# Two transformer blocks with mixed attention branches, pooling and gated feed-forward layers

A Trainium2 kernel in raw Bass, and a series of changes to it. Each change is traced through the code, then its result is given.

`build_chunks` lists the weight chunks in the order in which they are multiplied, and `build_plan` lays out a sequence of named steps for each engine. `mm(c)` adds the two matmul parts of a chunk, and it calls `hook` between them and after the evacuation steps; each `hook` places `k` stages, one by default, of every chain of side work queued in `side`. A step adds one to its engine's counter (`pe_done`, `act_done`, `dve_done`, `pool_done`), and `at(name, ...)` is the count that another engine awaits. `run` issues one engine's steps in plan order, and every engine except PE also waits for its own earlier steps, apart from the `hi` and `lo` steps. Weights are split into high and low parts in a ring of three slots, and the eight PSUM banks are handed on through `take`, which records the last reader of each.

## The inputs

The reference program's inputs, by name, type and shape:

~~~text
x: float32 [1, 256, 1024]
mem: float32 [1, 256, 1024]
norm_mix: float32 [1, 1024]
w_in: float32 [1, 1024, 8204]
fox_fbias: float32 [1, 4]
fox_qnorm: float32 [1, 128]
fox_knorm: float32 [1, 128]
gdn_conv: float32 [1, 4, 1536]
gdn_a_log: float32 [1, 4]
gdn_dt_bias: float32 [1, 4]
gdn_onorm: float32 [1, 128]
gate_bias: float32 [1, 3072]
w_oa: float32 [1, 512, 1024]
w_ob: float32 [1, 512, 1024]
w_oc: float32 [1, 512, 1024]
w_out: float32 [1, 1024, 1024]
norm_xq: float32 [1, 1024]
norm_mem: float32 [1, 1024]
w_mq: float32 [1, 1024, 512]
w_mkv: float32 [1, 1024, 1024]
mq_norm: float32 [1, 128]
mk_norm: float32 [1, 128]
w_mo: float32 [1, 512, 1024]
norm_ffn: float32 [1, 1024]
w_up: float32 [1, 1024, 5632]
ffn_conv: float32 [1, 3, 5632]
ffn_conv_b: float32 [1, 5632]
w_down: float32 [1, 2816, 1024]
mem_2: float32 [1, 256, 1024]
ffn1_pre_g_2: float32 [1, 1024]
ffn1_w_gate_2: float32 [1, 1024, 2816]
ffn1_w_up_2: float32 [1, 1024, 2816]
ffn1_w_down_2: float32 [1, 2816, 1024]
ffn1_post_g_2: float32 [1, 1024]
mix_pre_g_2: float32 [1, 1024]
w_in_2: float32 [1, 1024, 2048]
pool_w_2: float32 [1, 4, 128, 128]
pool_scale_2: float32 [1, 512]
w_out_2: float32 [1, 1024, 1024]
mix_post_g_2: float32 [1, 1024]
xa_pre_g_2: float32 [1, 1024]
mem_g_2: float32 [1, 1024]
xa_wq_2: float32 [1, 1024, 1024]
xa_wkv_2: float32 [1, 1024, 2048]
xa_wo_2: float32 [1, 1024, 1024]
xa_post_g_2: float32 [1, 1024]
ffn2_pre_g_2: float32 [1, 1024]
ffn2_w_gate_2: float32 [1, 1024, 2816]
ffn2_w_up_2: float32 [1, 1024, 2816]
ffn2_w_down_2: float32 [1, 2816, 1024]
ffn2_post_g_2: float32 [1, 1024]
~~~

## The kernel

This version passes the check below. Parts that the changes do not touch are left out, as marked.

~~~python
from contextlib import ExitStack
import numpy as np
import concourse.bass as bass
from concourse import mybir
F32 = mybir.dt.float32
F32R = mybir.dt.float32r
ALU = mybir.AluOpType
ACT = mybir.ActivationFunctionType
AX_X = mybir.AxisListType.X
P = 128
T = 256
NT = T // P
D = 1024
KD = D // P
HD = 128
NH = 4
DFF = 2816
KF = DFF // P
EPS = 1e-6
NEG = -1e30
CH = 64
RING = 3
LEAD = 2
FQ, FK, FV, FF = 0, 512, 1024, 1536
GQ = 1540
GB = GQ + 3 * 512
GA = GB + 4
GZ = GA + 4
SQ = GZ + 512
SK, SV = SQ + 512, SQ + 1024
GATES = SQ + 3 * 512
# ... lines 32 to 45 left out
class Plan:
    def __init__(self):
        self.steps, self.number, self.engine = [], {}, {}
        self.count = {"pe": 0, "act": 0, "dve": 0, "pool": 0}
        self.chunks, self.bank_read, self.bank_wait, self.ready, self.fresh = [], {}, {}, {}, {}
    def add(self, engine, name, *args):
        self.count[engine] += 1
        self.steps.append((engine, name, args))
        self.number[(name, *args)] = self.count[engine]
        self.engine[name] = engine
    def take(self, user, banks, reader):
        self.bank_wait[user] = [r for r in dict.fromkeys(self.bank_read.get(b) for b in banks) if r]
        for b in banks:
            self.bank_read[b] = reader
def build_chunks(w):
    out = []
    def kpn(a):
        return a.rearrange("(k p) n -> p k n", p=P)
    def cols(name, c0, x, banks, evac, **k):
        out.append(dict(kind="A", srcs=[((0, 256), kpn(w[name][:, c0:c0 + 256]))], x=x, banks=banks, evac=evac, **k))
    def vals(name, c0, x, evac, **k):
        for half in range(2):
            out.append(dict(kind="V", half=half, srcs=[((0, 512), kpn(w[name][512 * half:512 * half + 512, c0:c0 + 512]))],
                            x=x, banks=(2, 3), evac=evac if half else None, **k))
    def rows(name, n, x, evac):
        for j in range(n):
            out.append(dict(kind="R", j=j, last=j == n - 1, srcs=[((0, 1024), kpn(w[name][256 * j:256 * j + 256, :]))],
                            x=x, banks=(4, 5, 6, 7), evac=evac if j == n - 1 else None, name=name))
# ... lines 74 to 102 left out
    for i in range(2):
        cols("w_mkv", 256 * i, "m1", (i,), "copy", to="mk", i=i)
    for i in range(2):
        cols("w_mq", 256 * i, "x", (i,), "copy", to="mq", i=i)
    vals("w_mkv", 512, "m1", "vcopy", to="mv")
    def xa_k(i):
        cols("xa_wkv_2", 256 * i, "m2", (i % 2,), "copy", to="xk", i=i)
    def xa_v(i):
        vals("xa_wkv_2", 1024 + 512 * i, "m2", "vcopy", to="xv%d" % i)
    xa_k(0)
    xa_k(1)
    rows("w_mo", 2, "ym", "resid")
    xa_k(2)
    def ffn(f, gate, up, down, c_up):
        for i in range(KF // 2):
            b = 2 * ((KF // 2 - 1 - i) % 4)
            cols(gate, 256 * i, "x", (b,), None, f=f, i=i, part="gate")
            cols(up, c_up + 256 * i, "x", (b + 1,), "ffn", f=f, i=i, part="up")
        rows(down, KF // 2, "h%d" % f, "resid" if f == 0 else "post")
    ffn(0, "w_up", "w_up", "w_down", DFF)
    xa_k(3)
    ffn(1, "ffn1_w_gate_2", "ffn1_w_up_2", "ffn1_w_down_2", 0)
    xa_v(0)
    win = "w_in_2"
    vals(win, 1024, "x", "vcopy", to="bv")
    for n, i in enumerate((0, 2, 1, 3)):
        cols(win, 256 * i, "x", (n % 2,), "copy", to="qk", i=i)
    for i in range(2):
        cols(win, 1536 + 256 * i, "x", (i % 2,), "copy", to="pin", i=i)
    rows("w_out_2", 4, "y5", "post")
    xa_v(1)
    for i in range(4):
        cols("xa_wq_2", 256 * i, "x", (i % 2,), "copy", to="xq", i=i)
    rows("xa_wo_2", 4, "y5", "post")
    ffn(2, "ffn2_w_gate_2", "ffn2_w_up_2", "ffn2_w_down_2", 0)
    for c in out:
        c.setdefault("name", "")
    return out
def build_plan(chunks):
    pl = Plan()
    pl.chunks = chunks
    n = len(chunks)
    side, late = [], []
    ready = {f"y{br}": [("yl", br)] for br in range(3)}
    ready["ym"] = [("ol", "mem", 2), ("ol", "mem", 3)]
    def hook(k=1):
        for chain in list(side):
            for _ in range(k):
                if chain:
                    for s in chain.pop(0):
                        place(s)
        side[:] = [chain for chain in side if chain]
    def place(s):
        if callable(s):
# ... lines 157 to 159 left out
    def drain():
        while side:
            hook()
    def split(c):
        if c < n:
            pl.add("act", "hi", c)
            pl.add("dve", "lo", c)
    def mm(c, k=1):
        ch = chunks[c]
        if ch["x"][0] == "h":
            pl.ready[c] = [("fl", int(ch["x"][1]), ch["j"])]
        elif ch["x"] in ("x", "m1", "m2"):
            pl.ready[c], pl.fresh[c] = [], ready[ch["x"]]
            if ch["kind"] != "V" or ch["half"]:
                ready[ch["x"]] = None
        else:
            pl.ready[c] = ready[ch["x"]]
        split(c + LEAD)
        ev = ch["evac"]
        end = {"conv": ("cv_add", c), "copy": ("copy", c), "vcopy": ("copy", c), "gz": ("copy", c), "gate": ("copy", c),
               "rows": ("rows0",), "gated": ("gated", c), "resid": ("resid", c), "post": ("post2", c)}
        if ch["kind"] in "AOS":
            if "f" in ch:
                reader = ("cd", ch["i"]) if ch["f"] == 0 else ("fm" if ch["part"] == "up" else "fs", ch["f"], ch["i"])
            else:
                reader = end[ev]
            pl.take(("mm", c, 0), ch["banks"], reader)
        elif ch["kind"] == "V" and ch["half"] == 0:
            pl.take(("mm", c, 0), ch["banks"], ("copy", c + 1))
        elif ch["kind"] == "R" and ch["j"] == 0:
            e = c
            while not chunks[e]["last"]:
                e += 1
            pl.take(("mm", c, 0), ch["banks"], end[chunks[e]["evac"]][:1] + (e, 1))
        for s in late:
            pl.add(*s)
        late.clear()
        pl.add("pe", "mm", c, 0)
        hook(k)
        pl.add("pe", "mm", c, 1)
        if ev == "rows":
            pl.add("dve", "rows0")
        elif ev == "conv":
            pl.add("act", "cv_mul", c)
            pl.add("dve", "cv_add", c)
            late.append(("act", "cv_silu", c))
        elif ev in ("copy", "vcopy", "gz", "gate"):
            pl.add("act", "copy", c)
        elif ev == "gated":
            pl.add("dve", "gated", c)
        elif ev == "resid":
            for t in range(NT):
                pl.add("dve", "resid", c, t)
        elif ev == "post":
            pl.add("act", "post1", c)
            for t in range(NT):
                pl.add("dve", "post2", c, t)
        elif ev == "ffn":
            f, i = ch["f"], ch["i"]
            if f == 0:
                pl.add("act", "ca", i)
                pl.add("dve", "cd", i)
            rest = [("act", "fs", f, i), ("dve", "fm", f, i), ("act", "fh", f, i), ("dve", "fl", f, i)]
            if f == 0:
                late.extend(rest)
            else:
                for s in rest:
                    pl.add(*s)
        hook(k)
    def norm(name, into="x"):
        norm_scale(name)
        norm_turn(name, into)
    def norm_scale(name):
        for t in range(NT):
            pl.add("act", "ns", name, t)
        pl.add("act", "nr", name)
        for t in range(NT):
            pl.add("dve", "nd", name, t)
    def norm_turn(name, into):
        for j in range(4):
            pl.take(("nt", name, j), (j,), ("nl", name, j))
            pl.add("pe", "nt", name, j)
            pl.add("act", "nh", name, j)
            pl.add("dve", "nl", name, j)
        ready[into] = ("nl", name)
    def hn(job):
        return [[("act", "hn_sq", job), ("pe", "hn_sum", job), ("act", "hn_r", job), ("dve", "hn_mul", job)]]
    def gdn(t):
        c = [[("pe", "g_dec", t), ("dve", "g_mask", t), ("act", "g_exp", t)],
             [("pe", "g_kk", t), ("dve", "g_m", t), ("pool", "g_eye", t)],
             [("pe", "g_turn", t), ("act", "g_kb", t), ("dve", "g_vb", t)]]
        c += [[("pool", "l_mask", t, 0), ("pe", "l_u", t, 0), ("dve", "l_upd", t, 0)]]
        for l in range(1, 6):
            c += [[("pool", "l_mask", t, l), ("pe", "l_u", t, l), ("act", "l_uc", t, l)],
                  [("pe", "l_x", t, l), ("dve", "l_upd", t, l)]]
        c += [[("pe", "g_uw", t), ("dve", "g_u", t), ("act", "g_w", t)],
              [("pe", "g_bc", t), ("act", "g_egc", t), ("dve", "g_qg", t)]]
# ... lines 257 to 259 left out
        return c
    def attend(kind, h):
        lane = kind, h
        return [[("pe", "sc", *lane), ("dve", "sm", *lane), ("act", "ex", *lane), ("dve", "pn", *lane)],
                [("pe", "pt", *lane), ("act", "pc", *lane)],
                [("pe", "pv", *lane), ("act", "oc", *lane)] + ([] if kind == "fox" else [("dve", "ol", *lane)])]
    def stick(h):
        return [[("pe", "z_s", h), ("act", "z_e", h), ("dve", "z_lk", h)],
                [("pe", "z_rc", h), ("dve", "z_w", h), ("act", "z_x", h)],
                [("pe", "z_o", h), ("act", "z_oc", h)]]
# ... lines 270 to 301 left out
    for h in range(NH):
        b += attend("fox", h)
    if not any(chain is b for chain in side):
        side.append(b)
    for _ in range(6):
        mm(c)
        c += 1
    for h in range(NH):
        b += stick(h)
    if not any(chain is b for chain in side):
        side.append(b)
    for _ in range(2):
        mm(c)
        c += 1
    pl.add("act", "gzs")
    for _ in range(12):
        mm(c)
        c += 1
    while b:
        hook(1)
    for br in (2, 0):
        pl.add("act", "yh", br)
        pl.add("dve", "yl", br)
        if br == 2:
            pl.add("act", "gsig")
        for _ in range(2):
            mm(c)
            c += 1
    drain()
    pl.add("act", "yh", 1)
    pl.add("dve", "yl", 1)
    for _ in range(2):
        mm(c)
        c += 1
    for q in range(4):
        pl.add("dve", "mix", q)
        pl.add("act", "mixh", q)
        pl.add("dve", "mixl", q)
    ready["x"] = ("mixl",)
    pl.add("pool", "mem_load")
    mm(c)
    mm(c + 1)
    mm(c + 2)
    norm_scale("norm_mem")
    mm(c + 3)
    norm_turn("norm_mem", "m1")
    c += 4
    mm(c)
    mm(c + 1)
    c += 2
    norm("norm_xq")
    for j in ("mk0", "mk1"):
        side.append(hn(j))
    pl.add("pool", "mem2_load")
    for _ in range(2):
        mm(c)
        c += 1
    drain()
    side.append(hn("mq0") + hn("mq1"))
    mm(c)
    mm(c + 1)
    c += 2
    drain()
    norm("mem_g_2", "m2")
    for lane in range(2):
        side.append(attend("mem", lane) + attend("mem", lane + 2))
    mm(c)
    mm(c + 1)
# ... lines 370 to 375 left out
    c += 1
    norm("norm_ffn")
    pl.add("pool", "gain_load", 0)
    for _ in range(KF + KF // 2):
# ... lines 380 to 383 left out
    c += 1
    norm("ffn1_pre_g_2")
    for _ in range(KF + KF // 2):
        mm(c)
        c += 1
    pl.add("act", "tables", "mix")
    mm(c)
    mm(c + 1)
    c += 2
    pl.add("pool", "gain_load", 1)
    norm("mix_pre_g_2")
    pl.add("pool", "pool_tables")
    for _ in range(4):
        mm(c)
        c += 1
    for lane in range(2):
        side.append(sum((attend("moba", h) for h in range(lane, 8, 2)), []))
    for _ in range(4):
        mm(c)
        c += 1
    for g in range(4):
        pl.add("dve", "pl_win", g)
        hook()
    drain()
    for g in range(4):
        pl.add("pe", "pl_mm", g)
        pl.add("act", "pl_h", g)
        pl.add("dve", "pl_l", g)
    ready["y5"] = [("ol", "moba", 6), ("ol", "moba", 7), ("pl_l", 3)]
    for _ in range(4):
        mm(c)
        c += 1
    mm(c)
    mm(c + 1)
    c += 2
    pl.add("pool", "gain_load", 2)
    norm("xa_pre_g_2")
    for i in range(4):
        mm(c)
        c += 1
        if i < 2:
            side.append(attend("xa", i) + attend("xa", i + 2))
    drain()
    ready["y5"] = [("ol", "xa", 2), ("ol", "xa", 3)]
    for _ in range(4):
        mm(c)
        c += 1
    pl.add("pool", "gain_load", 3)
    norm("ffn2_pre_g_2")
    for _ in range(KF + KF // 2):
        mm(c)
# ... lines 435 to 437 left out
def two_blocks_kernel(nc, w, out):
# ... lines 439 to 441 left out
    with ExitStack() as fixed:
        def sb(name, shape, dt=F32, stack=fixed):
            return stack.enter_context(nc.sbuf_tensor(name, shape, dt))
# ... lines 445 to 526 left out
        CA = [sb(f"CA{i}", [P, 2, 512], stack=r3) for i in range(2)]
        SG = [sb(f"SG{i}", [P, 512], stack=r3) for i in range(2)]
# ... lines 529 to 543 left out
        banks = fixed.enter_context(nc.psum_tensor("banks", [P, 8, 512], F32))
        def bank(i):
            return banks[:, i, :]
        def sem(name):
            return fixed.enter_context(nc.semaphore(name))
        pe_done, act_done, dve_done, pool_done = (sem(s) for s in ("pe_done", "act_done", "dve_done", "pool_done"))
        DONE = {"pe": pe_done, "act": act_done, "dve": dve_done, "pool": pool_done}
# ... lines 551 to 554 left out
        def at(name, *args):
            return plan.number[(name, *args)]
# ... lines 557 to 560 left out
        N_PAR = 2
        LOG_EXP = "natural_log_exp_and_others"
        last = {ch["name"]: c for c, ch in enumerate(chunks) if ch["kind"] == "R"}
        LAST_ROWS = {"norm_xq": last["w_out"], "norm_ffn": last["w_mo"], "ffn1_pre_g_2": last["w_down"],
                     "mix_pre_g_2": last["ffn1_w_down_2"], "xa_pre_g_2": last["w_out_2"], "ffn2_pre_g_2": last["xa_wo_2"]}
        NORM_BEFORE = {"norm_xq": "norm_mem", "mem_g_2": "norm_xq", "norm_ffn": "mem_g_2", "ffn1_pre_g_2": "norm_ffn"}
        LAST_NORM = {last["ffn1_w_down_2"]: "ffn1_pre_g_2", last["w_out_2"]: "mix_pre_g_2", last["xa_wo_2"]: "xa_pre_g_2",
                     last["ffn2_w_down_2"]: "ffn2_pre_g_2"}
        POSTS = [c for c, ch in enumerate(chunks) if ch["evac"] == "post"]
        def width(ch):
            return {"A": 256, "S": 256, "V": 512, "O": 512, "R": 1024}[ch["kind"]]
        def chunk_of(to, i):
            return max(c for c, ch in enumerate(chunks)
                       if (ch.get("to") == to or ch["evac"] == to) and (i is None or ch.get("i") == i))
        def pair(f, i):
            cg, cu = (c for c, ch in enumerate(chunks) if ch.get("f") == f and ch.get("i") == i)
            return cg, cu
        def run(e, engine, steps):
            n = 0
            for eng, name, args in plan.steps:
                if eng != engine:
                    continue
                if n and engine != "pe" and name not in ("hi", "lo"):
                    e.wait_ge(DONE[engine], n)
                steps[name](*args)
                n += 1
        def gate_row(i):
            return gates[0:4, i, :]
# ... lines 589 to 594 left out
        XHL = {"x": (xh, xl), "m1": (mh, ml), "m2": (m2h, m2l), "ym": (y2h, y2l), "y5": (y5h, y5l),
# ... lines 596 to 598 left out
        NORM = {"norm_mix": (x, xh, xl), "norm_xq": (x, xh, xl), "norm_ffn": (x, xh, xl), "norm_mem": (memx, mh, ml),
                "ffn1_pre_g_2": (x, xh, xl), "mix_pre_g_2": (x, xh, xl), "xa_pre_g_2": (x, xh, xl),
                "ffn2_pre_g_2": (x, xh, xl), "mem_g_2": (memx, m2h, m2l)}
        TO = {"fq": fq_, "fk": fk_, "sq": sq_, "sk": sk_, "mk": mk_, "mq": mq_, "qk": qk_, "xk": xk_, "xq": qk_,
              "pin": pin, "fv": fv_, "sv": sv_, "mv": mv_, "bv": bv_, "xv0": xv_[:, :, 0:512], "xv1": xv_[:, :, 512:1024]}
        def pcolumn(name, i=0):
            return pcol[:, COL[name] + i:COL[name] + i + 1]
        HN = {}
# ... lines 607 to 615 left out
        HN_BEFORE = {}
        for jobs in (("gq0", "gk0", "gq1", "gk1", "go0", "go1"), ("fq0", "fq1", "fk0", "fk1"), ("mk0", "mk1", "mq0", "mq1")):
            HN_BEFORE |= dict(zip(jobs[1:], jobs))
        FACTOR = {"fox": 1.0, "mem": float(HD) ** -0.5, "moba": 64.0 ** -0.5, "xa": 256.0 ** -0.5}
        SLOPE = [2.0 ** (-(h + 1)) for h in range(8)]
        def lane(kind, h):
            l = 1 if kind == "fox" else h % 2
            s, pt = {"fox": (S1, PT1), "mem": (S2[l], PT2[l])}.get(kind, (S5[l], PT5[l]))
            return s, pt, 4 + 2 * l, 5 + 2 * l, nmx[l], rsm[l], rrc[l]
        def before(kind, h):
            d = 1 if kind == "fox" else 2
            return h - d if h >= d else None
        def values(kind, h):
            return {"fox": lambda: fv_[:, :, h * HD:(h + 1) * HD], "mem": lambda: mv_[:, :, h * HD:(h + 1) * HD],
                    "moba": lambda: bv_[:, :, h * 64:(h + 1) * 64], "xa": lambda: xv_[:, :, h * 256:(h + 1) * 256]}[kind]()
        def mat(t):
            return t[:, :].rearrange("p (a b) -> p a b", a=2) if len(t.shape) == 2 else t.rearrange("p h t -> p (h t)").rearrange("p (a b) -> p a b", a=2)
        def per_head(t):
            return t.rearrange("p (h e) -> p h e", h=NH)
        def flat(t):
            return t.rearrange("p a b -> p (a b)") if len(t.shape) == 3 else t
# ... lines 637 to 655 left out
        def _(pool):
            linked = [0]
            def link(ins):
                linked[0] += 1
                ins.then_inc(pool_link, 1)
                pool.wait_ge(pool_link, linked[0])
            def select(outp, inp, pattern, base, cm, fill, op=ALU.is_ge):
                return pool.affine_select(out=outp, in_=inp, pattern=pattern, compare_op=op, fill=fill,
                                          base=base, channel_multiplier=cm)
            def consts():
                link(pool.memset(ident[:, :], 0.0))
                link(select(ident[:, :], ident[:, :], [[-1, P]], 0, 1, 1.0, ALU.not_equal))
                link(pool.memset(ones[:, :], 1.0))
                pool.memset(eps, EPS).then_inc(pool_done, 1)
            def consts2():
                link(pool.memset(sel[:, :, :], 0.0))
# ... lines 672 to 686 left out
                for l in range(6):
# ... lines 688 to 694 left out
                    small_block = big
                ins.then_inc(pool_done, 1)
            def g_eye(t):
                if t:
                    pool.wait_ge(dve_done, at("r_s", 0, 1))
                    pool.wait_ge(pe_done, at("g_uw", 0))
                eye = ident[:, :].unsqueeze(1).to_broadcast([P, NH, P])
                pool.tensor_copy(gX[:, :, :], eye)
                pool.tensor_copy(gY[:, :, :], eye).then_inc(pool_done, 1)
            def l_mask(t, l):
                pool.wait_ge(dve_done, at("g_m", t))
                if l >= 2:
                    pool.wait_ge(pe_done, at("l_u", t, l - 2))
                    if l == 2:
                        pool.wait_ge(dve_done, at("l_upd", t, 0))
                elif t:
                    pool.wait_ge(dve_done, at("r_s", 0, 1))
                pool.tensor_tensor(gMs[l % 2][:, :, :], gM[:, :, :], lev[:, l, :].unsqueeze(1).to_broadcast([P, NH, P]),
                                   ALU.mult).then_inc(pool_done, 1)
            def mem_load():
                pool.wait_ge(dve_done, at("mixl", 3))
                pool.dma_start(memx[:, :, :], w["mem"].rearrange("(t p) d -> p t d", p=P)).then_inc(mem_in, 16)
                pool.memset(small[:, 60:61], 0.0).then_inc(pool_done, 1)
            def gain_load(i):
                if i:
# ... lines 720 to 723 left out
                pool.dma_start(gain[:, :], w[name].to_broadcast([P, D])).then_inc(gains_in, 16)
                pool.memset(small[:, 61:62], 0.0).then_inc(pool_done, 1)
            def mem2_load():
                pool.wait_ge(dve_done, at("nd", "norm_mem", 1))
                pool.dma_start(memx[:, :, :], w["mem_2"].rearrange("(t p) d -> p t d", p=P)).then_inc(mem2_in, 16)
                pool.memset(small[:, 62:63], 0.0).then_inc(pool_done, 1)
            def pool_tables():
                pool.wait_ge(dve_done, at("nl", "mix_pre_g_2", 3))
                pool.dma_start(poolw[:, :, :], w["pool_w_2"].rearrange("(g c) d -> c g d", c=P)).then_inc(pw_in, 16)
                link(pool.iota(dist[:, :, :], [[P, NT], [-1, T]], 0, 1, allow_small_or_imprecise_dtypes=True))
                link(select(dist[:, :, :], dist[:, :, :], [[P, NT], [-1, T]], 0, 1, -NEG))
                link(pool.iota(rcnt[:, :, 0:16], [[0, 4], [1, 16]], 1, 0, allow_small_or_imprecise_dtypes=True))
                for g in range(4):
                    pool.memset(rcnt[:, g, 16:T], 1.0 / (2 << g))
                    ins = pool.tensor_scalar(rcnt[:, g, 0:16], rcnt[:, g, 0:16], float(2 << g), None, ALU.min)
                ins.then_inc(pool_done, 1)
            run(pool, "pool", locals())
        @block.tensor
        def _(pe):
            def params():
                pe.wait_ge(par_in, 16 * N_PAR)
                pe.wait_ge(pool_done, at("consts"))
                for j in range(3):
                    ins = pe.transpose(bank(4)[:, j * P:(j + 1) * P], prow[:, j, :], ident[:, :])
                ins.then_inc(pe_done, 1)
            def mm(c, part):
                ch = chunks[c]
                slot, (Xh, Xl), b = c % RING, XHL[ch["x"]], ch["banks"]
                if part == 0:
                    pe.wait_ge(dve_done, at("lo", c))
                    for step in plan.ready[c]:
                        pe.wait_ge(DONE[plan.engine[step[0]]], at(*step))
                    for step in plan.bank_wait.get(("mm", c, 0), []):
                        pe.wait_ge(DONE[plan.engine[step[0]]], at(*step))
                n = width(ch)
                wh, wl = (t[slot][:, :].rearrange("p (k n) -> p k n", n=n) for t in (whi, wlo))
                if ch["kind"] in "SA":
                    if ch["kind"] == "S":
                        cols_, o = slice(0, P), bank(b[0])[:, 0:T]
                        ks = range(4 * part, 4 * part + 4)
                    else:
                        cols_, o = slice(part * P, (part + 1) * P), bank(b[0])[:, part * T:(part + 1) * T]
                        ks = range(KD)
                    for k in ks:
                        if k % 2 == 0 and part == 0 and c in plan.fresh and plan.fresh[c]:
                            pe.wait_ge(dve_done, at(*plan.fresh[c], k // 2))
                        for i, (a, v) in enumerate(((wh, Xh), (wh, Xl), (wl, Xh))):
                            ins = pe.matmul(o, a[:, k, cols_], v[:, k, :],
                                            start=(k == 0 and i == 0), stop=(k == KD - 1 and i == 2))
                elif ch["kind"] == "O":
                    for m in range(2):
                        o = (2 * part + m) * P
                        for k in range(NH):
                            for i, (a, v) in enumerate(((wh, Xh), (wh, Xl), (wl, Xh))):
                                ins = pe.matmul(bank(b[part])[:, m * T:(m + 1) * T], a[:, k, o:o + P], v[:, k, :],
                                                start=(k == 0 and i == 0), stop=(k == NH - 1 and i == 2))
                elif ch["kind"] == "V":
                    for kk in range(2 * part, 2 * part + 2):
                        k = 4 * ch["half"] + kk
                        if k % 2 == 0 and c in plan.fresh and plan.fresh[c]:
                            pe.wait_ge(dve_done, at(*plan.fresh[c], k // 2))
                        for t in range(NT):
                            for i, (v, a) in enumerate(((Xh, wh), (Xh, wl), (Xl, wh))):
                                ins = pe.matmul(bank(b[t]), v[:, k, t * P:(t + 1) * P], a[:, kk, :],
                                                start=(k == 0 and i == 0), stop=(k == KD - 1 and i == 2))
                else:
                    k = 2 * ch["j"] + part
                    if ch["name"] == "w_out" and part == 0:
                        pe.wait_ge(dve_done, at("mixl", ch["j"]))
                    for t in range(NT):
                        for nb in range(2):
                            for i, (v, a) in enumerate(((Xh, wh), (Xh, wl), (Xl, wh))):
                                ins = pe.matmul(bank(b[2 * t + nb]), v[:, k, t * P:(t + 1) * P], a[:, part, nb * 512:(nb + 1) * 512],
                                                start=(k == 0 and i == 0), stop=(ch["last"] and part == 1 and i == 2))
                ins.then_inc(pe_done, 1)
# ... lines 799 to 832 left out
            def g_dec(t):
                pe.wait_ge(dve_done, at("hn_mul", "gk1"))
                pe.wait_ge(pool_done, at("consts2"))
                if t:
                    pe.wait_ge(act_done, at("r_oc", 0, 1))
# ... lines 838 to 863 left out
            def l_u(t, l):
                pe.wait_ge(pool_done, at("l_mask", t, l))
                if l:
                    pe.wait_ge(dve_done, at("l_upd", t, l - 1))
                else:
                    pe.wait_ge(act_done, at("g_kb", t))
# ... lines 870 to 885 left out
            def g_uw(t):
                pe.wait_ge(dve_done, at("l_upd", t, 5))
                for h in range(NH):
                    pe.matmul(bank(4)[:, h * P:(h + 1) * P], gY[:, h, :], gVb[:, h, :], start=True, stop=True)
# ... lines 890 to 919 left out
            def sc(kind, h):
                s_, pt_, b, *_ = lane(kind, h)
                p = before(kind, h)
                if p is not None:
                    pe.wait_ge(act_done, at("oc", kind, p))
                    if kind != "fox":
                        pe.wait_ge(dve_done, at("ol", kind, p))
                if kind == "fox":
                    pe.wait_ge(dve_done, at("hn_mul", "fk1"))
                    pe.wait_ge(pool_done, at("consts2"))
                elif kind == "mem":
                    pe.wait_ge(dve_done, at("hn_mul", "mq1"))
                elif kind == "moba":
                    pe.wait_ge(act_done, at("copy", chunk_of("qk", 2 + h // 4)))
                else:
                    pe.wait_ge(act_done, at("copy", chunk_of("xq", h)))
                for t in range(NT):
                    q = slice(t * P, (t + 1) * P)
                    o = bank(b)[:, t * T:(t + 1) * T]
                    if kind == "fox":
                        pe.matmul(o, fq_[:, h, q], fk_[:, h, :], start=True, stop=False)
                        pe.matmul(o, cf[0:4, q], sel[0:4, h, :], start=False, stop=False)
                        ins = pe.matmul(o, sel[0:4, h, 0:P], ncf[0:4, :], start=False, stop=True)
                    elif kind == "mem":
                        ins = pe.matmul(o, mq_[:, h, q], mk_[:, h, :], start=True, stop=True)
# ... lines 945 to 951 left out
            def pt(kind, h):
                s_, pt_, b0, b, *_ = lane(kind, h)
                pe.wait_ge(dve_done, at("pn", kind, h))
                p = before(kind, h)
# ... lines 956 to 962 left out
            def pv(kind, h):
                s_, pt_, b, *_ = lane(kind, h)
                pe.wait_ge(act_done, at("pc", kind, h))
                if kind in ("mem", "xa", "moba", "fox"):
                    pe.wait_ge(act_done, at("copy", chunk_of({"mem": "mv", "xa": "xv1", "moba": "bv", "fox": "fv"}[kind], None)))
                v = values(kind, h)
                r0 = 64 * (h % 2) if kind == "moba" else 0
# ... lines 970 to 975 left out
            def z_s(h):
                if h:
                    pe.wait_ge(act_done, at("z_oc", h - 1))
                else:
                    pe.wait_ge(act_done, at("oc", "fox", NH - 1))
                    pe.wait_ge(act_done, at("copy", chunk_of("sk", 1)))
                pe.matmul(bank(6)[:, 0:T], sk_[:, h, 0:P], sq_[:, h, :], start=True, stop=True)
                pe.matmul(bank(6)[:, T:T + P], sk_[:, h, P:T], sq_[:, h, P:T], start=True, stop=True).then_inc(pe_done, 1)
# ... lines 984 to 990 left out
            def z_o(h):
                pe.wait_ge(act_done, at("z_x", h))
                pe.wait_ge(act_done, at("copy", chunk_of("sv", None)))
                pe.matmul(bank(6)[:, 0:T], sv_[:, 0, h * HD:(h + 1) * HD], S1[:, 0:T], start=True, stop=False)
                pe.matmul(bank(6)[:, P:T], sv_[:, 1, h * HD:(h + 1) * HD], S1[:, T:T + P], start=False, stop=True).then_inc(pe_done, 1)
# ... lines 996 to 1004 left out
        def _(act):
            linked = [0]
            def link(ins):
                linked[0] += 1
                ins.then_inc(act_link, 1)
                act.wait_ge(act_link, linked[0])
            nc.scalar.preload_act_table_set(LOG_EXP)
            def tables(phase):
                ins = nc.scalar.preload_act_table_set(LOG_EXP)
                act.activation(small[:, 59:60], eps, ACT.Copy).then_inc(act_done, 1)
# ... lines 1015 to 1034 left out
            def nr(name):
                act.wait_ge(pool_done, at("consts"))
                link(act.activation(rn, ms, ACT.Ln, bias=eps, scale=1.0 / D))
                act.activation(rn, rn, ACT.Exp, scale=-0.5).then_inc(act_done, 1)
# ... lines 1039 to 1053 left out
            def rows4():
                act.wait_ge(dve_done, at("rows3"))
                act.activation(EGC, gc[:, :], ACT.Exp)
                act.activation(ETAIL, TAIL, ACT.Exp).then_inc(act_done, 1)
            def cv_mul(c):
# ... lines 1059 to 1064 left out
                ins.then_inc(act_done, 1)
            def cv_silu(c):
                i = chunks[c]["i"]
                act.wait_ge(dve_done, at("cv_add", c))
                d = (gq_, gk_, gv_)[i // 2][:, 2 * (i % 2):2 * (i % 2) + 2, :]
                act.activation(d, d, ACT.Silu).then_inc(act_done, 1)
            def copy(c):
                ch = chunks[c]
                act.wait_ge(pe_done, at("mm", c, 1))
# ... lines 1074 to 1082 left out
                else:
                    if ch["i"] == 0:
                        act.wait_ge(dve_done, at("rows7"))
                        act.wait_ge(pool_done, at("consts2"))
                    for m in range(2):
                        f = 2 * ch["i"] + m
# ... lines 1089 to 1091 left out
            def gzs():
                act.activation(gz_[:, :, :], gz_[:, :, :], ACT.Silu)
                nc.scalar.preload_act_table_set(LOG_EXP)
                act.activation(small[:, 59:60], eps, ACT.Copy).then_inc(act_done, 1)
            def gsig():
                for br in (2, 0, 1):
                    g = gates[:, 8 * br:8 * br + 8, :]
# ... lines 1099 to 1113 left out
            def g_exp(t):
                act.wait_ge(dve_done, at("g_mask", t))
                act.activation(gM[:, :, :], gM[:, :, :], ACT.Exp)
                act.activation(gAT[:, :, :], gAT[:, :, :], ACT.Exp).then_inc(act_done, 1)
# ... lines 1118 to 1124 left out
            def l_uc(t, l):
                act.wait_ge(pe_done, at("l_u", t, l))
                act.activation(gU[:, :, :], per_head(bank(4)), ACT.Copy).then_inc(act_done, 1)
            def g_w(t):
                act.wait_ge(pe_done, at("g_uw", t))
                act.activation(gU[:, :, :], per_head(bank(5)), ACT.Copy).then_inc(act_done, 1)
            def g_egc(t):
                act.wait_ge(pe_done, at("g_bc", t))
                act.activation(gX[:, :, :], per_head(bank(4)), ACT.Exp).then_inc(act_done, 1)
            def r_oc(t, j):
                act.wait_ge(pe_done, at("r_o", t, j))
                s = slice(t * P + j * CH, t * P + (j + 1) * CH)
                act.activation(gq_[:, :, s], bank(5)[:, 0:NH * CH].rearrange("p (h e) -> p h e", h=NH), ACT.Copy).then_inc(act_done, 1)
# ... lines 1138 to 1179 left out
            def z_x(h):
                act.wait_ge(dve_done, at("z_w", h))
                act.activation(S1[:, 0:T + P], S1[:, 0:T + P], ACT.Exp).then_inc(act_done, 1)
            def z_oc(h):
                act.wait_ge(pe_done, at("z_o", h))
                act.activation(sq_[:, h, :], bank(6)[:, 0:T], ACT.Copy).then_inc(act_done, 1)
            def yh(br):
                act.wait_ge(pe_done, at("z_o", NH - 1))
                act.wait_ge(dve_done, at("hn_mul", "fk1"))
                if br == 1:
                    act.wait_ge(dve_done, at("hn_mul", "go1"))
                act.activation(ybh[br][:, :, :], (fq_, gq_, sq_)[br][:, :, :], ACT.Copy).then_inc(act_done, 1)
            def mixh(q):
                act.wait_ge(dve_done, at("mix", q))
                act.activation(xh[:, 2 * q:2 * q + 2, :], gates[:, 2 * q:2 * q + 2, :], ACT.Copy).then_inc(act_done, 1)
            def ca(i):
                cg, cu = pair(0, i)
                act.wait_ge(pe_done, at("mm", cu, 1))
                if i >= 2:
                    act.wait_ge(dve_done, at("fm", 0, i - 2))
                for a, c in enumerate((cg, cu)):
                    for m in range(2):
# ... lines 1202 to 1204 left out
                ins.then_inc(act_done, 1)
            def fs(f, i):
                cg, cu = pair(f, i)
                if i >= 2:
                    act.wait_ge(dve_done, at("fl", f, i - 2))
                if f == 0:
                    act.wait_ge(dve_done, at("cd", i))
# ... lines 1212 to 1215 left out
                ins.then_inc(act_done, 1)
            def fh(f, i):
                act.wait_ge(dve_done, at("fm", f, i))
                act.activation(hh[:, 2 * i:2 * i + 2, :], mat(SG[i % 2]), ACT.Copy).then_inc(act_done, 1)
            def post1(c):
# ... lines 1221 to 1229 left out
            def pl_h(g):
                act.wait_ge(pe_done, at("pl_mm", g))
                act.activation(y5h[:, 4 + g, :], bank(4 + g)[:, 0:T], ACT.Copy, scale=pcolumn("pool_scale_2", g)).then_inc(act_done, 1)
            run(act, "act", locals())
        @block.vector
        def _(dve):
            linked = [0]
            def link(ins):
                linked[0] += 1
                ins.then_inc(dve_link, 1)
                dve.wait_ge(dve_link, linked[0])
            def lo(c):
                dve.wait_ge(act_done, at("hi", c))
                dve.tensor_tensor(wlo[c % RING][:, :], raw[c % RING][:, :], whi[c % RING][:, :], ALU.subtract).then_inc(dve_done, 1)
            def params_c():
                dve.wait_ge(pe_done, at("params"))
                link(dve.tensor_copy(pcol[:, :], bank(4)[:, 0:3 * P]))
                dve.tensor_scalar(gsc, pcolumn("fox_qnorm"), float(HD) ** -0.5, None, ALU.mult).then_inc(dve_done, 1)
            def nd(name, t):
                dst = xs1 if name == "norm_mix" else xs
# ... lines 1250 to 1259 left out
            def rows0():
                dve.wait_ge(pe_done, at("mm", chunk_of("rows", None), 1))
                dve.tensor_copy(R12, bank(chunks[chunk_of("rows", None)]["banks"][0])[0:12, 0:T]).then_inc(dve_done, 1)
            def rows1():
                dve.wait_ge(pe_done, at("rows0p"))
# ... lines 1265 to 1286 left out
            def rows5():
                dve.wait_ge(act_done, at("rows4"))
                dve.tensor_tensor(BEGC, BETA, EGC, ALU.mult).then_inc(dve_done, 1)
# ... lines 1290 to 1305 left out
            def hn_mul(job):
# ... lines 1307 to 1309 left out
                if gate is not None:
                    dve.wait_ge(act_done, at("copy", chunk_of("gz", 1)))
                    link(ins)
                    ins = dve.tensor_tensor(dst, dst, gate, ALU.mult)
                ins.then_inc(dve_done, 1)
            def g_mask(t):
# ... lines 1316 to 1325 left out
                for h in range(NH):
                    ins = dve.scalar_tensor_tensor(gM[:, h, :], gM[:, h, :], gcols[:, t, 0, h:h + 1], strict[:, :], ALU.mult, ALU.mult)
                ins.then_inc(dve_done, 1)
            def g_vb(t):
                dve.wait_ge(pe_done, at("g_turn", t))
                for h in range(NH):
                    ins = dve.tensor_scalar(gVb[:, h, :], bank(5)[:, h * P:(h + 1) * P], gcols[:, t, 0, h:h + 1], None, ALU.mult)
                ins.then_inc(dve_done, 1)
            def l_upd(t, l):
                dve.wait_ge(pool_done, at("l_mask", t, l))
                if l == 0:
                    dve.wait_ge(pe_done, at("l_u", t, 0))
                    dve.tensor_tensor(gX[:, :, :], gX[:, :, :], gMs[0][:, :, :], ALU.subtract)
                else:
                    dve.wait_ge(pe_done, at("l_x", t, l))
                    if l < 5:
                        dve.tensor_tensor(gX[:, :, :], gX[:, :, :], per_head(bank(5)), ALU.subtract)
                dve.tensor_tensor(gY[:, :, :], gY[:, :, :], per_head(bank(4)), ALU.subtract).then_inc(dve_done, 1)
            def g_u(t):
                dve.wait_ge(pe_done, at("g_uw", t))
                dve.wait_ge(pool_done, at("l_mask", t, 5))
                dve.tensor_copy(gM[:, :, :], per_head(bank(4))).then_inc(dve_done, 1)
            def g_qg(t):
# ... lines 1349 to 1362 left out
            def sm(kind, h):
# ... lines 1364 to 1371 left out
                elif kind == "moba":
                    dve.wait_ge(pool_done, at("pool_tables"))
                    link(dve.scalar_tensor_tensor(mat(s_), dist[:, :, :], -SLOPE[h] / FACTOR[kind], v, ALU.mult, ALU.add))
                    v = mat(s_)
# ... lines 1376 to 1408 left out
            def z_w(h):
# ... lines 1410 to 1412 left out
                for o in (0, T):
                    ins = dve.tensor_tensor(S1[:, o:o + P], S1[:, o:o + P], sba[:, :], ALU.add)
                ins.then_inc(dve_done, 1)
            def yl_(br):
                dve.wait_ge(act_done, at("yh", br))
                dve.tensor_tensor(ybl[br][:, :, :], (fq_, gq_, sq_)[br][:, :, :], ybh[br][:, :, :], ALU.subtract).then_inc(dve_done, 1)
            def gated(c):
                ch = chunks[c]
                dve.wait_ge(pe_done, at("mm", c, 1))
                dve.wait_ge(act_done, at("gsig"))
                for q in range(2):
                    g = gates[:, 8 * ch["br"] + 4 * ch["i"] + 2 * q:8 * ch["br"] + 4 * ch["i"] + 2 * q + 2, :]
                    ins = dve.tensor_tensor(g, g, bank(ch["banks"][q]).rearrange("p (a b) -> p a b", a=2), ALU.mult)
                ins.then_inc(dve_done, 1)
            def mix(q):
                g = [gates[:, 8 * br + 2 * q:8 * br + 2 * q + 2, :] for br in range(3)]
                link(dve.tensor_tensor(g[0], g[0], g[1], ALU.add))
                dve.tensor_tensor(g[0], g[0], g[2], ALU.add).then_inc(dve_done, 1)
            def mixl(q):
# ... lines 1432 to 1445 left out
            def cd(i):
# ... lines 1447 to 1456 left out
                ins.then_inc(dve_done, 1)
            def fm(f, i):
                dve.wait_ge(act_done, at("fs", f, i))
                if f == 0:
                    other = CA[i % 2][:, 1, :]
# ... lines 1462 to 1464 left out
                dve.tensor_tensor(SG[i % 2][:, :], SG[i % 2][:, :], other, ALU.mult).then_inc(dve_done, 1)
            def fl(f, i):
                dve.wait_ge(act_done, at("fh", f, i))
                dve.tensor_tensor(hl[:, 2 * i:2 * i + 2, :], mat(SG[i % 2]), hh[:, 2 * i:2 * i + 2, :], ALU.subtract).then_inc(dve_done, 1)
            def pl_win(g):
                dve.wait_ge(act_done, at("copy", chunk_of("pin", 1)))
                dve.wait_ge(pool_done, at("pool_tables"))
                cur = pin[:, g, :]
                if g == 0:
                    link(dve.reciprocal(rcnt[:, :, 0:16], rcnt[:, :, 0:16]))
                for l in range(g + 1):
                    s, nxt = 1 << l, win[:, l % 2, :]
                    dve.tensor_copy(nxt[:, 0:s], cur[:, 0:s])
                    link(dve.tensor_tensor(nxt[:, s:T], cur[:, s:T], cur[:, 0:T - s], ALU.add))
                    cur = nxt
                link(dve.tensor_tensor(cur, cur, rcnt[:, g, :], ALU.mult))
                dve.tensor_tensor(pin[:, g, :], cur, pin[:, g, :], ALU.subtract).then_inc(dve_done, 1)
            def pl_l(g):
                dve.wait_ge(act_done, at("pl_h", g))
# ... lines 1484 to 1488 left out
def kernel(**inputs):
# ... lines 1490 to 1501 left out
    for name, a in flat.items():
        a = np.ascontiguousarray(a)
        arrays[f"in_{name}"] = a
        w[name] = nc.dram_tensor(f"in_{name}", a.shape, mybir.dt.from_np(a.dtype), kind="ExternalInput").ap()
    out = nc.dram_tensor("out", (T, D), F32, kind="ExternalOutput").ap()
# ... lines 1507 to 1510 left out
~~~

## The check

Each version is built for the chip and then run in the instruction-level simulator with its race detector on. The run must end, and the outputs must be finite and agree with the reference within bounds. A version can fail by a data race (a PSUM bank conflict among them), a semaphore race, a deadlock, NaN or inf, wrong values, a read of memory that it has not written, or a refusal by the build. The simulator fills memory that was never written with NaN and refuses most reads of bytes that still belong to an earlier tile.

## Change 1, to the kernel above

~~~diff
--- before.py
+++ after.py
@@ -124,9 +124,9 @@
     ffn(1, "ffn1_w_gate_2", "ffn1_w_up_2", "ffn1_w_down_2", 0)
     xa_v(0)
     win = "w_in_2"
+    for i in range(4):
+        cols(win, 256 * i, "x", (i % 2,), "copy", to="qk", i=i)
     vals(win, 1024, "x", "vcopy", to="bv")
-    for n, i in enumerate((0, 2, 1, 3)):
-        cols(win, 256 * i, "x", (n % 2,), "copy", to="qk", i=i)
     for i in range(2):
         cols(win, 1536 + 256 * i, "x", (i % 2,), "copy", to="pin", i=i)
     rows("w_out_2", 4, "y5", "post")
@@ -191,9 +191,6 @@
             while not chunks[e]["last"]:
                 e += 1
             pl.take(("mm", c, 0), ch["banks"], end[chunks[e]["evac"]][:1] + (e, 1))
-        for s in late:
-            pl.add(*s)
-        late.clear()
         pl.add("pe", "mm", c, 0)
         hook(k)
         pl.add("pe", "mm", c, 1)
@@ -202,7 +199,7 @@
         elif ev == "conv":
             pl.add("act", "cv_mul", c)
             pl.add("dve", "cv_add", c)
-            late.append(("act", "cv_silu", c))
+            pl.add("act", "cv_silu", c)
         elif ev in ("copy", "vcopy", "gz", "gate"):
             pl.add("act", "copy", c)
         elif ev == "gated":
@@ -219,23 +216,17 @@
             if f == 0:
                 pl.add("act", "ca", i)
                 pl.add("dve", "cd", i)
-            rest = [("act", "fs", f, i), ("dve", "fm", f, i), ("act", "fh", f, i), ("dve", "fl", f, i)]
-            if f == 0:
-                late.extend(rest)
-            else:
-                for s in rest:
-                    pl.add(*s)
+            pl.add("act", "fs", f, i)
+            pl.add("dve", "fm", f, i)
+            pl.add("act", "fh", f, i)
+            pl.add("dve", "fl", f, i)
         hook(k)
     def norm(name, into="x"):
-        norm_scale(name)
-        norm_turn(name, into)
-    def norm_scale(name):
         for t in range(NT):
             pl.add("act", "ns", name, t)
         pl.add("act", "nr", name)
         for t in range(NT):
             pl.add("dve", "nd", name, t)
-    def norm_turn(name, into):
         for j in range(4):
             pl.take(("nt", name, j), (j,), ("nl", name, j))
             pl.add("pe", "nt", name, j)
@@ -319,11 +310,10 @@
         c += 1
     while b:
         hook(1)
+    pl.add("act", "gsig")
     for br in (2, 0):
         pl.add("act", "yh", br)
         pl.add("dve", "yl", br)
-        if br == 2:
-            pl.add("act", "gsig")
         for _ in range(2):
             mm(c)
             c += 1
@@ -341,10 +331,9 @@
     pl.add("pool", "mem_load")
     mm(c)
     mm(c + 1)
+    norm("norm_mem", "m1")
     mm(c + 2)
-    norm_scale("norm_mem")
     mm(c + 3)
-    norm_turn("norm_mem", "m1")
     c += 4
     mm(c)
     mm(c + 1)
@@ -396,9 +385,11 @@
     for _ in range(4):
         mm(c)
         c += 1
+    mm(c)
+    c += 1
     for lane in range(2):
         side.append(sum((attend("moba", h) for h in range(lane, 8, 2)), []))
-    for _ in range(4):
+    for _ in range(3):
         mm(c)
         c += 1
     for g in range(4):
@@ -418,11 +409,11 @@
     c += 2
     pl.add("pool", "gain_load", 2)
     norm("xa_pre_g_2")
-    for i in range(4):
+    for _ in range(4):
         mm(c)
         c += 1
-        if i < 2:
-            side.append(attend("xa", i) + attend("xa", i + 2))
+    for lane in range(2):
+        side.append(attend("xa", lane) + attend("xa", lane + 2))
     drain()
     ready["y5"] = [("ol", "xa", 2), ("ol", "xa", 3)]
     for _ in range(4):
@@ -732,10 +723,9 @@
                 pool.dma_start(poolw[:, :, :], w["pool_w_2"].rearrange("(g c) d -> c g d", c=P)).then_inc(pw_in, 16)
                 link(pool.iota(dist[:, :, :], [[P, NT], [-1, T]], 0, 1, allow_small_or_imprecise_dtypes=True))
                 link(select(dist[:, :, :], dist[:, :, :], [[P, NT], [-1, T]], 0, 1, -NEG))
-                link(pool.iota(rcnt[:, :, 0:16], [[0, 4], [1, 16]], 1, 0, allow_small_or_imprecise_dtypes=True))
+                link(pool.iota(rcnt[:, :, :], [[0, 4], [1, T]], 1, 0, allow_small_or_imprecise_dtypes=True))
                 for g in range(4):
-                    pool.memset(rcnt[:, g, 16:T], 1.0 / (2 << g))
-                    ins = pool.tensor_scalar(rcnt[:, g, 0:16], rcnt[:, g, 0:16], float(2 << g), None, ALU.min)
+                    ins = pool.tensor_scalar(rcnt[:, g, :], rcnt[:, g, :], float(2 << g), None, ALU.min)
                 ins.then_inc(pool_done, 1)
             run(pool, "pool", locals())
         @block.tensor
@@ -930,9 +920,9 @@
                 elif kind == "mem":
                     pe.wait_ge(dve_done, at("hn_mul", "mq1"))
                 elif kind == "moba":
-                    pe.wait_ge(act_done, at("copy", chunk_of("qk", 2 + h // 4)))
+                    pe.wait_ge(act_done, at("copy", chunk_of("qk", 3)))
                 else:
-                    pe.wait_ge(act_done, at("copy", chunk_of("xq", h)))
+                    pe.wait_ge(act_done, at("copy", chunk_of("xq", 3)))
                 for t in range(NT):
                     q = slice(t * P, (t + 1) * P)
                     o = bank(b)[:, t * T:(t + 1) * T]
@@ -1419,7 +1409,7 @@
             def gated(c):
                 ch = chunks[c]
                 dve.wait_ge(pe_done, at("mm", c, 1))
-                dve.wait_ge(act_done, at("gsig"))
+                dve.wait_ge(act_done, at("copy", chunk_of("gate", 11)))
                 for q in range(2):
                     g = gates[:, 8 * ch["br"] + 4 * ch["i"] + 2 * q:8 * ch["br"] + 4 * ch["i"] + 2 * q + 2, :]
                     ins = dve.tensor_tensor(g, g, bank(ch["banks"][q]).rearrange("p (a b) -> p a b", a=2), ALU.mult)
@@ -1471,7 +1461,7 @@
                 dve.wait_ge(pool_done, at("pool_tables"))
                 cur = pin[:, g, :]
                 if g == 0:
-                    link(dve.reciprocal(rcnt[:, :, 0:16], rcnt[:, :, 0:16]))
+                    link(dve.reciprocal(rcnt.rearrange("p g t -> p (g t)"), rcnt.rearrange("p g t -> p (g t)")))
                 for l in range(g + 1):
                     s, nxt = 1 << l, win[:, l % 2, :]
                     dve.tensor_copy(nxt[:, 0:s], cur[:, 0:s])
~~~

The change restores plainer ordering for the `qk`/`bv` chunks, deferred steps, `norm_mem`, `gsig` and attention chains, computes all of `rcnt` by iota and reciprocal, and alters the waits in `gated` and `sc`. Two things are to be checked: whether `gated` reads `gates` only after `gsig` has written them, and whether each moba `pv` follows, on the tensor queue, the matmuls of the `bv` copy it awaits.

`pl.add("act", "gsig")` now stands ahead of `for br in (2, 0):`, so ACT runs `gsig` and then `yh` for branch 2. In `run`, `e.wait_ge(DONE[engine], n)` holds `yh` until all earlier ACT steps, `gsig` among them, have finished. The `yl` step waits with `dve.wait_ge(act_done, at("yh", br))` and precedes the `gated` steps of the `mm(c)` calls after it. `gated` therefore multiplies what `gsig` wrote, although its own wait names only the last gate copy.

The chunk order is `qk` 0 to 3, two `bv` halves, two `pin`. Four `mm` calls take `qk`, the added `mm(c)` takes `bv` half 0, and then the moba chains are queued. In half 1, the first `hook` places stage one (`sc`) between the parts; `mm(c, 1)` and `copy` follow; the second `hook` places `pt`. `pv` is stage three and falls inside the first `pin` chunk, behind both `bv` parts. `sc` awaits `qk` 3, also fully ahead.

In `rcnt`, iota, minimum and reciprocal all cover 256 columns.

Verdict: it passes the check.

Result: the version passed the check.

## Change 2, on top of change 1

~~~diff
--- before.py
+++ after.py
@@ -142,7 +142,7 @@
     pl = Plan()
     pl.chunks = chunks
     n = len(chunks)
-    side, late = [], []
+    side = []
     ready = {f"y{br}": [("yl", br)] for br in range(3)}
     ready["ym"] = [("ol", "mem", 2), ("ol", "mem", 3)]
     def hook(k=1):
@@ -170,8 +170,7 @@
             pl.ready[c] = [("fl", int(ch["x"][1]), ch["j"])]
         elif ch["x"] in ("x", "m1", "m2"):
             pl.ready[c], pl.fresh[c] = [], ready[ch["x"]]
-            if ch["kind"] != "V" or ch["half"]:
-                ready[ch["x"]] = None
+            ready[ch["x"]] = None
         else:
             pl.ready[c] = ready[ch["x"]]
         split(c + LEAD)
@@ -385,11 +384,9 @@
     for _ in range(4):
         mm(c)
         c += 1
-    mm(c)
-    c += 1
     for lane in range(2):
         side.append(sum((attend("moba", h) for h in range(lane, 8, 2)), []))
-    for _ in range(3):
+    for _ in range(4):
         mm(c)
         c += 1
     for g in range(4):
@@ -696,8 +693,6 @@
                 pool.wait_ge(dve_done, at("g_m", t))
                 if l >= 2:
                     pool.wait_ge(pe_done, at("l_u", t, l - 2))
-                    if l == 2:
-                        pool.wait_ge(dve_done, at("l_upd", t, 0))
                 elif t:
                     pool.wait_ge(dve_done, at("r_s", 0, 1))
                 pool.tensor_tensor(gMs[l % 2][:, :, :], gM[:, :, :], lev[:, l, :].unsqueeze(1).to_broadcast([P, NH, P]),
@@ -1322,7 +1317,7 @@
                     ins = dve.tensor_scalar(gVb[:, h, :], bank(5)[:, h * P:(h + 1) * P], gcols[:, t, 0, h:h + 1], None, ALU.mult)
                 ins.then_inc(dve_done, 1)
             def l_upd(t, l):
-                dve.wait_ge(pool_done, at("l_mask", t, l))
+                dve.wait_ge(pool_done, at("g_eye", t))
                 if l == 0:
                     dve.wait_ge(pe_done, at("l_u", t, 0))
                     dve.tensor_tensor(gX[:, :, :], gX[:, :, :], gMs[0][:, :, :], ALU.subtract)
~~~

The change queues the moba chains one chunk earlier, clears `ready` at its first use, drops a wait from `l_mask`, and makes `l_upd` wait on `g_eye` instead of `l_mask`. Two things are to be checked: whether `l_upd(t, 0)` has finished reading `gMs[0]` before `l_mask(t, 2)` overwrites it, and whether each moba `pv` follows, on the tensor queue, both parts of the `bv` chunk whose copy it awaits.

`l_mask(t, l)` on Pool fills `gMs[l % 2]`, so levels 0 and 2 share `gMs[0]`. `l_upd(t, 0)` on DVE reads it in `dve.tensor_tensor(gX[:, :, :], gX[:, :, :], gMs[0][:, :, :], ALU.subtract)`, after `dve.wait_ge(pe_done, at("l_u", t, 0))`. With its inner wait gone, `l_mask(t, 2)` waits for `g_m`, for Pool's own earlier steps and for `at("l_u", t, l - 2)`, which is the same `l_u(t, 0)`. One increment of `pe_done` thus releases the reader and the overwriter, and neither waits for the other; `g_eye`, which `l_upd` now awaits, lies before the masks. From `t` 0 on, Pool's write of level 2 and DVE's read of level 0 are unordered: a data race.

Four `mm` calls take `qk` 0 to 3, then the moba chains are queued. `bv` half 0 uses stages one and two, so `pv` lands between the parts of half 1. It awaits the `bv` copy, which awaits part 1 behind `pv` on PE: a deadlock too. That is the second block; `r_oc` fills `gq_`, which `yh` copies in the first, so the race is met first.

Verdict: it fails with a data race.

Result: the version failed with a data race.

~~~text
RaceCondition: Single-core race (core 0)
READ(gMs0) without proper synchronization with prior op WRITE(gMs0) which is Pool instruction #47, but this READ is only synchronized with Pool instructions through #45.
Prior Instruction I-518 :  PL TensorTensor wait:S[pe_done]>=42 out=[dt.float32@gMs0_set:[[512, 128], [1, 512]]] in=[dt.float32@gM_set:[[512, 128], [1, 512]], dt.float32@lev_set+256:[[768, 128], [0, 4], [1, 128]]] op=AluOpType.mult  update:S[pool_done]++1
Current Instruction I-11211 : DVE TensorTensor wait:S[pe_done]>=42 out=[dt.float32@gX_set:[[512, 128], [1, 512]]] in=[dt.float32@gX_set:[[512, 128], [1, 512]], dt.float32@gMs0_set:[[512, 128], [1, 512]]] op=AluOpType.subtract 
~~~

## Change 3, to the kernel above

~~~diff
--- before.py
+++ after.py
@@ -124,9 +124,9 @@
     ffn(1, "ffn1_w_gate_2", "ffn1_w_up_2", "ffn1_w_down_2", 0)
     xa_v(0)
     win = "w_in_2"
+    for i in range(4):
+        cols(win, 256 * i, "x", (i % 2,), "copy", to="qk", i=i)
     vals(win, 1024, "x", "vcopy", to="bv")
-    for n, i in enumerate((0, 2, 1, 3)):
-        cols(win, 256 * i, "x", (n % 2,), "copy", to="qk", i=i)
     for i in range(2):
         cols(win, 1536 + 256 * i, "x", (i % 2,), "copy", to="pin", i=i)
     rows("w_out_2", 4, "y5", "post")
~~~

The change places the four `qk` chunks, in index order, ahead of the two `bv` chunks, leaving the point where the moba chains are queued as it was. Two things are to be checked: whether each moba `pv` follows, on the tensor queue, both parts of the `bv` chunk whose copy it awaits, and whether the `qk` copy awaited by `sc` covers the query and key columns that head reads.

After `norm("mix_pre_g_2")`, four `mm` calls now take `qk` 0 to 3, and the moba chains are queued before any `bv` chunk. The two hooks of `bv` half 0 place stage one (`sc`) and stage two (`pt`, `pc`) of heads 0 and 1. In half 1, `mm(c, 0)` is added and the `hook` places stage three: `pv` and `oc` of both heads. Only then come `mm(c, 1)` and `copy`.

`pv` of head 0 awaits the copy of `chunk_of("bv", None)`, half 1. On ACT that copy is the third step from there: `oc` of head 0, `oc` of head 1, `copy`. PE's wait therefore lacks three counts of `act_done`. ACT stands at the first `oc`, which needs one more count of `pe_done`, from that same `pv`. The copy itself awaits `mm(c, 1)`, queued behind `pv`. PE waits for ACT and ACT for PE: a deadlock.

For `sc`, copies run in index order on ACT. Waiting for `qk` chunk `2 + h // 4` also covers chunk `h // 4`, so heads 0 to 3 have chunks 0 and 2, and heads 4 to 7 have 1 and 3. That place holds.

Verdict: it deadlocks.

Result: the version deadlocked.

~~~text
DeadlockException: Deadlock detected!
simulate(): machine quiescent with 15 timeline(s) still parked — deadlock:
  Core 0: PE waits for ACT, ACT waits for PE.
  Core 0: PE is stuck at I-6905 (Matmult, kernel.py:974): act_done (Sem101) is 390 and must be >= 393. ACT I-10556 (Activation, kernel.py:1164) would add 1, but ACT is stuck at it; 129 more instructions would add to it.
  Core 0: ACT is stuck at I-10556 (Activation, kernel.py:1164): pe_done (Sem100) is 382 and must be >= 383. PE I-6906 (Matmult, kernel.py:974) would add 1, but comes 1 instruction after I-6905, where PE is stuck; 142 more instructions would add to it.
[cut]
~~~
